# A change to a kernel

A Trainium2 kernel in raw Bass. Each change is traced through the code before it is run; then its result is given, and at the end why.

## The inputs

From the reference program:

~~~python
D_MODEL = 1024
BATCH = 1
SEQ = 256
DEPTH = 2
ATTN_WIDTH = D_MODEL // 2
HEAD_DIM = 64
N_ATTN_HEADS = ATTN_WIDTH // HEAD_DIM
DILATED_PATTERNS = ((128, 1), (512, 4), (2048, 16))
REL_BUCKETS = 32
REL_MAX_DISTANCE = 1024
SSM_WIDTH = D_MODEL - ATTN_WIDTH
SSM_GROUP = 16
SSM_GROUPS = SSM_WIDTH // SSM_GROUP
SSM_STATE = 64
STEP_MIN = 1e-3
STEP_MAX = 1e-1
PEER_HEADS = 8
PEER_KEYS = 128
PEER_EXPERTS = PEER_KEYS * PEER_KEYS
PEER_QUERY_DIM = 128
PEER_TOPK = 16
PEER_CHUNK = 128
EPS = 1e-6
NEG_INF = -1e30
kernel_name = "hybrid_dilated_attn_s5_peer_encoder"
_drawn_inputs = setup_inputs
def setup_inputs(seed: int = 0) -> dict:
    key = jax.random.key(seed)
    ks = jax.random.split(key, 24)
    f32 = jnp.float32
    def nrm(k, shape, scale):
        return jax.random.normal(k, shape, f32) * scale
    mix_in = 3 * ATTN_WIDTH + SSM_WIDTH
    ssm_shape = (DEPTH, 2, SSM_GROUPS, SSM_STATE)
    return {
        "x": nrm(ks[0], (BATCH, SEQ, D_MODEL), 1.0),
        "w_in": nrm(ks[1], (DEPTH, D_MODEL, mix_in), D_MODEL ** -0.5),
        "w_out": nrm(ks[2], (DEPTH, D_MODEL, D_MODEL), D_MODEL ** -0.5),
        "rel_bias": nrm(ks[3], (REL_BUCKETS, N_ATTN_HEADS), 0.5),
        "g_attn": 1.0 + nrm(ks[4], (DEPTH, ATTN_WIDTH), 0.05),
        "g_ssm": 1.0 + nrm(ks[5], (DEPTH, SSM_WIDTH), 0.05),
        "norm_mix": 1.0 + nrm(ks[6], (DEPTH, D_MODEL), 0.05),
        "norm_ffn": 1.0 + nrm(ks[7], (DEPTH, D_MODEL), 0.05),
        "lam_re": -0.5 + nrm(ks[8], ssm_shape, 0.01),
        "lam_im": math.pi * jnp.arange(SSM_STATE, dtype=f32) + nrm(ks[9], ssm_shape, 0.01),
        "log_step": jax.random.uniform(ks[10], (DEPTH, 2, SSM_GROUPS), f32,
                                       minval=math.log(STEP_MIN), maxval=math.log(STEP_MAX)),
        "b_re": nrm(ks[11], (DEPTH, 2, SSM_GROUPS, SSM_STATE, SSM_GROUP), (2 * SSM_GROUP) ** -0.5),
        "b_im": nrm(ks[12], (DEPTH, 2, SSM_GROUPS, SSM_STATE, SSM_GROUP), (2 * SSM_GROUP) ** -0.5),
        "c_re": nrm(ks[13], (DEPTH, 2, SSM_GROUPS, SSM_GROUP, SSM_STATE), (2 * SSM_STATE) ** -0.5),
        "c_im": nrm(ks[14], (DEPTH, 2, SSM_GROUPS, SSM_GROUP, SSM_STATE), (2 * SSM_STATE) ** -0.5),
        "d_skip": nrm(ks[15], (DEPTH, SSM_WIDTH), 1.0),
        "w_glu": nrm(ks[16], (DEPTH, SSM_WIDTH, 2 * SSM_WIDTH), SSM_WIDTH ** -0.5),
        "w_query": nrm(ks[17], (DEPTH, D_MODEL, PEER_HEADS * PEER_QUERY_DIM), D_MODEL ** -0.5),
        "sub_keys": nrm(ks[18], (DEPTH, 2, PEER_HEADS, PEER_KEYS, PEER_QUERY_DIM // 2),
                         (PEER_QUERY_DIM // 2) ** -0.5),
        "expert_u": nrm(ks[19], (DEPTH, PEER_EXPERTS, D_MODEL), D_MODEL ** -0.5),
        "expert_v": nrm(ks[20], (DEPTH, PEER_EXPERTS, D_MODEL), PEER_HEADS ** -0.5),
        "norm_final": 1.0 + nrm(ks[21], (D_MODEL,), 0.05),
    }
def setup_inputs(seed=0):
    import zlib
    import numpy as np
    out = dict(_drawn_inputs(seed))
    spreads = {}
    factors = {}
    for name, (base, spread) in spreads.items():
        noise = np.random.default_rng([zlib.crc32(name.encode()), seed]).standard_normal(out[name].shape)
        drawn = base * np.exp(spread * noise) if base else spread * noise
        out[name] = __import__('jax').numpy.asarray(drawn.astype(out[name].dtype))
    for name, factor in factors.items():
        out[name] = (out[name] * factor).astype(out[name].dtype)
    return out
~~~

## The kernel

This version passes the check below. Parts that the changes do not touch are left out, as marked.

~~~python
import concourse.bass as bass
from concourse import mybir
from contextlib import ExitStack
F32 = mybir.dt.float32
F32R = mybir.dt.float32r
U32 = mybir.dt.uint32
ALU = mybir.AluOpType
ACT = mybir.ActivationFunctionType
AX = mybir.AxisListType
P = 128
D = 1024
S = 256
DEPTH = 2
AW = 512
HD = 64
NH = 8
NQ = 4
DC = D // P
TT = S // P
NT = 8
# ... lines 21 to 25 left out
ROUND = 12582912.0
# ... lines 27 to 34 left out
TOEP = 2 * S
# ... lines 36 to 39 left out
SLOTS = 6
# ... lines 41 to 59 left out
def encoder(nc, x, w_in, w_out, w_glu, w_query, keys, expert_u, expert_v, rel_bias, gains,
            norm_final, ssm_par, ssm_b, ssm_c, consts, bucket_rows, out):
    ctx = ExitStack()
    with ctx:
        def sb(name, shape, dt=F32):
            return ctx.enter_context(nc.sbuf_tensor(name, shape, dt))
        def sem(name):
            return ctx.enter_context(nc.semaphore(name))
        cst = sb("cst", [P, NCONST])
        ident, antiident, iota = cst[:, 0:P], cst[:, P:2 * P], cst[:, 2 * P:3 * P]
        steps_ab = cst[:, 3 * P:3 * P + 32]
        iota16 = cst[:, 2 * P:2 * P + TOPK]
        gain = sb("gain", [P, 28])
        g_mix, g_ffn, g_cat, d_skip = gain[:, 0:8], gain[:, 8:16], gain[:, 16:24], gain[:, 24:28]
        tiny = sb("tiny", [P, 5])
        eps_c, half_pi_c, one_c, quarter_c, half_c = (tiny[:, i:i + 1] for i in range(5))
# ... lines 76 to 99 left out
        arena = sb("arena", [P, PK * S])
        gates = arena[:, :].rearrange("p (c t) -> p c t", t=S)
        at = [0]
        def take(words):
            at[0] += words
            assert at[0] <= PK * S
            return arena[:, at[0] - words:at[0]]
        xs_f = take(TT * D)
        xs = xs_f.rearrange("p (a n) -> p a n", a=TT)
        angle = take(NQ * NT * 32).rearrange("p (n j) -> p n j", j=32)
        par = take(3 * 32).rearrange("p (k n) -> p k n", k=3)
        sm = take(24 * 32).rearrange("p (k n) -> p k n", k=24)
        PAR_READ = -(-at[0] // S)
        c_low_f = take(3 * 2 * NT * 32)
        c_half = [f.rearrange("p (j n m) -> p j n m", j=3, n=2 * NT) for f in (c_low_f, side[:, :])]
        bias_at = at[0]
        bias_f = take(NH * 3 * P)
        bias = bias_f.rearrange("p (h n) -> p h n", h=NH)
# ... lines 118 to 121 left out
        raw_at = at[0]
# ... lines 123 to 126 left out
        attn_f = take(TT * AW)
        attn = attn_f.rearrange("p (a n) -> p a n", a=TT)
        C_RAW = NQ * NT * 2 * 32
        C_TMP = 2 * 2 * NT * 32
# ... lines 131 to 134 left out
        turn_f = take(SLOTS * 2 * S)
        state = turn_f.rearrange("p (s r t) -> p s r t", s=SLOTS, r=2)
        turn2 = take(2 * 2 * S).rearrange("p (s r t) -> p s r t", s=2, r=2)
# ... lines 138 to 144 left out
        w_out_sb = arena[:, big:big + DC * D].rearrange("p (k n) -> p k n", k=DC)
        xn = arena[:, big + DC * D:big + DC * D + TT * D].rearrange("p (a n) -> p a n", a=TT)
        GFIN_READ = -(-(at[0] + D) // S)
# ... lines 148 to 158 stand in the diff
        hT_f = take(DC * S)
        hT = hT_f.rearrange("p (k t) -> p k t", k=DC)
        mixn = hT_f.rearrange("p (a n) -> p a n", a=TT)
        wq_slot = [f.rearrange("p (k n) -> p k n", k=DC) for f in (attn_f, slots)]
        key_slot = v_sb
        at[0] = big
        assert big + DC * D + TT * D >= EARLY * S
        def again(words):
# ... lines 167 to 185 left out
        assert at[0] <= stat_end - 32
        xb = xs
        gfin = b_f[:, 0:D]
        rows_sb = sel_T[0:33, 0:2, :].rearrange("p k t -> p (k t)")
# ... lines 190 to 205 stand in the diff
            return sum(n % NT not in DVE_TILES for n in range(m))
        ps = ctx.enter_context(nc.psum_tensor("ps", [P, 8, 512], F32))
        toep_d = nc.dram_tensor("toep_scratch", [NH, TOEP], F32, kind="Internal")
# ... lines 209 to 215 stand in the diff
        s_toep_sb = sem("s_toep_sb")
        s_toep_d = sem("s_toep_d")
        s_gain = sem("s_gain")
        s_par = sem("s_par")
        s_bias = sem("s_bias")
        s_layer = sem("s_layer")
        s_xsum = sem("s_xsum")
        s_rms = sem("s_rms")
        s_rstd = sem("s_rstd")
        s_xn = sem("s_xn")
        s_tr = sem("s_tr")
        s_hT = sem("s_hT")
# ... lines 228 to 230 left out
        s_coef = sem("s_coef")
        s_w_free = sem("s_w_free")
        s_w_u = sem("s_w_u")
        s_w_qk = sem("s_w_qk")
# ... lines 235 to 240 stand in the diff
        s_v_sb = sem("s_v_sb")
        s_turns = sem("s_turns")
        s_turn_read = sem("s_turn_read")
        s_tab = sem("s_tab")
        s_c = sem("s_c")
        s_bu = sem("s_bu")
        s_pp = sem("s_pp")
# ... lines 248 to 314 left out
        def over(ap, n):
            return ap.unsqueeze(1).broadcast_to([ap.shape[0], n, ap.shape[1]])
        @block.sync
        def _(sp):
# ... lines 319 to 325 stand in the diff
            overlap = bass.AP(toep_d, 0, [[1, P], [TOEP, NH], [1, 3 * P]])
            def load_u(l, c, s):
# ... lines 328 to 336 left out
            def load_c(l, at_raw):
                sp.dma_start(arena[:, at_raw:at_raw + C_RAW].rearrange("p (q w) -> p q w", q=NQ),
                             ssm_c[bass.ds(l * NQ, NQ), :, :].rearrange("q p w -> p q w")).then_inc(s_c_ld, 16)
            def load_b(it, half):
                sp.wait_ge(s_bu, NT * it + 4 + 4 * half)
                n = NT * P
                sp.dma_start(b_f[:, half * n:(half + 1) * n],
                             ssm_b[bass.ds(it, 1), :, half * n:(half + 1) * n].rearrange("o p n -> (o p) n"))\
                    .then_inc(s_b_ld[half], 16)
            def first_load(l, part):
                if part == 0:
                    load_w(l * NQ, 3, 1, s_w_u)
                elif part == 1:
                    load_w(l * NQ, 0, 2, s_w_qk)
                elif part == 2:
                    load_w(l * NQ, 2, 1, s_w_v)
# ... lines 353 to 360 stand in the diff
            def layer(l, more):
                sp.wait_ge(s_layer, 1 + l)
                with sp.Fori(0, NQ - 1) as q:
# ... lines 364 to 430 left out
                sp.dma_start(h_raw, hT).then_inc(s_hraw, 16)
# ... lines 432 to 468 left out
                load_c(l + 1 if more else l, raw_at)
                with sp.Fori(0, (WIDE - WIDE_AHEAD - 2) // 2 - 1) as i:
                    late_loads(i + 1)
                for c in range(PK - WIDE_AHEAD, PK):
                    next_v(c, c % 2)
                if not more:
# ... lines 475 to 483 stand in the diff
            for a in range(TT):
                sp.wait_ge(s_fin, a + 1)
                sp.dma_start(out[a * P:(a + 1) * P, :], xn[:, a, :]).then_inc(s_out, 16)
# ... lines 487 to 495 stand in the diff
                for c in range(DC):
                    m = pe.transpose(ps[:, 2 * a + c // 4, (c % 4) * P:(c % 4 + 1) * P],
                                     src[:, a, c * P:(c + 1) * P], ident)
                    if c % 4 == 3:
                        m.then_inc(sem_done, 1)
# ... lines 501 to 509 stand in the diff
                def project(q, kind, lo, hi):
                    it = l * NQ + q
# ... lines 512 to 532 left out
                def b_pair(q, p):
                    it, half = l * NQ + q, p // 2
                    if p % 2 == 0:
                        pe.wait_ge(s_b_ld[half], 16 * (it + 1))
# ... lines 537 to 546 left out
                def c_product(q, n, j, src):
                    k, o = n % 4, n // 4 * S
                    kind, part = ((0, 0), (2, 1), (1, 1), (2, 0))[j]
                    return pe.matmul(ps[32 * k:32 * k + 32, 7, o:o + S], c_of(q, kind, n), src[:, part, :],
                                     start=(j == 0), stop=(j == 3))
                def c_pair(q, p):
                    it = l * NQ + q
                    if p == 0:
                        pe.wait_ge(s_ysum, 1 + it)
                        pe.wait_ge(s_c, 2 * l + q // 2 + 1)
# ... lines 557 to 613 left out
                def attention(q, s, late):
                    if (s, late) == (0, True):
                        if q == 0:
                            pe.wait_ge(s_bias, 16 * (l + 1))
# ... lines 618 to 631 left out
                pe.wait_ge(s_hT, (2 * l + 1) * 4)
# ... lines 633 to 707 left out
                def first_query(a):
                    pe.wait_ge(s_hT, (2 * l + 1) * 4 + 2 * a + 2)
# ... lines 710 to 842 left out
                with pe.Fori(0, (WIDE - WIDE_AHEAD) // 4) as i:
                    for j in range(4):
                        c = i * 4 + j + WIDE_AT
                        down(c, j % 2)
                        pe.wait_ge(s_pre_late, l * WIDE + i * 4 + j + 1)
# ... lines 848 to 853 stand in the diff
            AHEAD_HALF = (0, 1, 0, 1, 0, 1, 0, 1)
            def fenced(func=ACT.Copy):
                act.activation(fence[0:1, 0:1], fence[0:1, 1:2], func)
            def table_of(func):
                act.drain()
                act.activation(fence[0:1, 0:1], fence[0:1, 1:2], func)
            def step_sizes(l):
                act.wait_ge(s_par, 16 * (l + 1))
                act.activation(sm[:, 0, :], par[:, 2, :], ACT.Exp).then_inc(s_p1, 1)
            def step_powers(l):
                act.wait_ge(s_p2, l + 1)
                act.activation(sm[:, 3, :], sm[:, 2, :], ACT.Exp)
                act.activation(sm[:, 9, :], sm[:, 7, :], ACT.Sin, scale=TWO_PI_BELOW)
                act.activation(sm[:, 8, :], sm[:, 7, :], ACT.Abs)
                act.drain()
                act.activation(sm[:, 10, :], sm[:, 8, :], ACT.Sin, scale=-TWO_PI_BELOW, bias=half_pi_c)\
# ... lines 870 to 891 stand in the diff
                    both = tab[:, :, tiles, :].rearrange("p s n t -> p s (n t)")
# ... lines 893 to 898 left out
                    act.activation(both[:, 0, :], ps[:, TURN_BANK, :], ACT.Abs, bias=quarter_c).then_inc(s_turn_read, 1)
# ... lines 900 to 902 left out
                    act.activation(both, both, ACT.Sin, scale=-TWO_PI_BELOW, bias=half_pi_c).then_inc(s_tab, 1)
# ... lines 904 to 910 left out
                def copy_qk(q):
                    act.wait_ge(s_proj, 3 + 3 * (l * NQ + q) + 2)
                    act.activation(qT, ps[:, 1, 0:S], ACT.Copy, scale=HD ** -0.5)
                    act.activation(kT, ps[:, 1, S:2 * S], ACT.Copy).then_inc(s_qk_sb, 1)
# ... lines 915 to 919 left out
                def exps(q, head):
                    act.wait_ge(s_max, (l * NQ + q) * 2 + head + 1)
                    for a in range(TT):
                        s = 2 * head + a
                        m = act.activation(probs[:, s, :], ps[:, SCORE_BANK[head], a * S:(a + 1) * S], ACT.Exp,
                                           bias=stat[:, 8 + s:9 + s], accum_out=stat[:, 12 + s:13 + s])
# ... lines 926 to 930 left out
                def gelu_y(q):
# ... lines 932 to 934 left out
                    act.activation(yT[:, q, :], ysum[:, 1, :], ACT.Gelu).then_inc(s_yT, 1)
                angles(0)
                copy_u(0)
                angles(1)
# ... lines 939 to 945 stand in the diff
                    if more:
# ... lines 947 to 966 left out
                act.activation(stat[:, 20:22], stat[:, 16:18], ACT.Sqrt, bias=eps_c, scale=1.0 / AW)\
                    .then_inc(s_rms, 1)
# ... lines 969 to 978 left out
                act.activation(stat[:, 22:24], stat[:, 18:20], ACT.Sqrt, bias=eps_c, scale=1.0 / AW)\
                    .then_inc(s_rms, 1)
                def high_u(c, s, nth):
                    act.wait_ge(s_u_ld[s], 16 * (l * U_LD[s] + WIDE_LD[s] + nth + 1))
                    act.wait_ge(s_u_mm, 2 + l * PK + c - 1)
                    act.activation(u_hl[s][:, 0, :, :], u_raw[s][:, :, :], ACT.Copy).then_inc(s_u_hi, 1)
                def high_early(c, k, nth, free=True):
# ... lines 986 to 991 left out
                    act.activation(early_hl[k][:, 0, :, :], early_raw[k].rearrange("p (k n) -> p k n", k=DC),
                                   ACT.Copy).then_inc(s_u_hi, 1)
# ... lines 994 to 997 left out
                for a in range(TT):
# ... lines 999 to 1001 left out
                    act.activation(stat[:, 2 + a:3 + a], stat[:, a:a + 1], ACT.Sqrt, bias=eps_c,
                                   scale=1.0 / D).then_inc(s_rms, 1)
                    act.wait_ge(s_hT, (2 * l + 1) * 4 + 2 * a + 2)
                    act.activation(h_hl[:, 0, :, a * P:(a + 1) * P], hT[:, :, a * P:(a + 1) * P], ACT.Copy)\
                        .then_inc(s_hhi, 1)
                def high_v(c, s, raw, signal, nth):
                    act.wait_ge(signal, 16 * nth)
                    act.wait_ge(s_v_mm, 2 + l * PK + c - 1)
                    act.activation(v_hl[s][:, 0, :], raw, ACT.Copy).then_inc(s_v_hi, 1)
# ... lines 1011 to 1023 left out
                def copy_q(h, bank=6):
                    act.wait_ge(s_q, l * PH + h + 1)
                    act.activation(qh, ps[:, bank, 0:S], ACT.Copy).then_inc(s_qh, 1)
# ... lines 1027 to 1055 left out
                act.activation(sel_T[:, 2, :], ps[:, 3, 0:S], ACT.Copy).then_inc(s_selT, 1)
# ... lines 1057 to 1076 left out
                for t in range(N_BATCH):
# ... lines 1078 to 1084 left out
                    act.activation(gates[:, EARLY:PK, t * HOT:(t + 1) * HOT],
                                   ps[:, t % GATE_BANKS, :].rearrange("p (t c) -> p c t", c=PK)[:, EARLY:PK, :],
                                   ACT.Copy).then_inc(s_gates, 1)
# ... lines 1088 to 1115 left out
                with act.Fori(0, (WIDE - WIDE_AHEAD) // 4) as i:
# ... lines 1117 to 1120 left out
                for j in range(WIDE_AHEAD):
                    n = WIDE - WIDE_AHEAD + j
# ... lines 1123 to 1137 stand in the diff
            dve.memset(fence[:, :], 0.0)
            dve.memset(eps_c, EPS)
# ... lines 1140 to 1150 left out
            dve.sem_inc(s_xsum, TT)
# ... lines 1152 to 1157 left out
            def tt(o, a, b, op):
                return dve.tensor_tensor(o, a, b, op)
# ... lines 1160 to 1168 stand in the diff
                tt(sig, lr, step, ALU.mult)
                dve.drain()
                dve.tensor_scalar(turns, theta, INV_TWO_PI, None, ALU.mult)
                dve.drain()
                dve.tensor_scalar(whole, turns, ROUND, ROUND, ALU.add, ALU.subtract)
                dve.drain()
                dve.scalar_tensor_tensor(theta, whole, -TWO_PI_A, theta, ALU.mult, ALU.add)
                dve.drain()
                dve.scalar_tensor_tensor(theta, whole, -TWO_PI_B, theta, ALU.mult, ALU.add)
                dve.drain()
                dve.tensor_scalar(sm[:, 6, :], theta, INV_TWO_PI, None, ALU.mult)
                dve.drain()
# ... lines 1181 to 1243 stand in the diff
                    dve.drain()
                    dve.tensor_scalar(xn[:, a, :], xs[:, a, :], stat[:, 4 + a:5 + a], None, ALU.mult)\
                        .then_inc(s_xn, 1)
                def gained(dst, a, g, transposed, count, done):
                    for j in range(2):
                        dve.wait_ge(transposed, count + 2 * a + j + 1)
# ... lines 1250 to 1260 stand in the diff
                    shape = [P, 2, 16, 16]
                    a_part = some[:, :, 0:16].unsqueeze(3).broadcast_to(shape)
                    if g < FIRST_PAIRS:
                        b_some = some[:, :, 16:32]
                    else:
                        o = n_all + (g - FIRST_PAIRS) * 32
                        b_some = ps[:, MAG_BANK, o:o + 32].rearrange("p (n b) -> p n b", n=2)
                    b_part = b_some.unsqueeze(2).broadcast_to(shape)
# ... lines 1269 to 1275 left out
                def turn_in(q, n):
# ... lines 1277 to 1285 left out
                    if n in DVE_TILES:
# ... lines 1287 to 1289 left out
                        tt(z[:, 1, :], z[:, 1, :], bu[:, 0, :], ALU.subtract).then_inc(s_pp, 1)
                    else:
# ... lines 1292 to 1294 left out
                        tt(turn2[:, s, :, :], bu, two(0, n), ALU.mult).then_inc(s_pp, 1)
                def scan(q, n):
# ... lines 1297 to 1303 left out
                    for r in range(2):
                        dve.tensor_tensor_scan(z[:, r, :], r_all, z[:, r, :], 0.0,
                                               ALU.mult, ALU.add).then_inc(s_state, 1)
# ... lines 1307 to 1320 left out
                def y_sum(q):
                    it = l * NQ + q
                    dve.wait_ge(s_y, SLOTS + (it + 1) * NT)
                    dve.scalar_tensor_tensor(ysum[:, 0, :], u_all[:, q, 0, :], d_skip[:, q:q + 1], ps[:, 7, 0:S],
                                             ALU.mult, ALU.add)
                    dve.drain()
                    dve.wait_ge(s_yT, 1 + it)
                    tt(ysum[:, 1, :], ysum[:, 0, :], ps[:, 7, S:2 * S][:, ::-1], ALU.add).then_inc(s_ysum, 1)
# ... lines 1329 to 1346 stand in the diff
                        y_sum(q - 1)
                    scan(q, 2 * s)
# ... lines 1349 to 1358 left out
                dve.wait_ge(s_rms, 6 * l + 3)
# ... lines 1360 to 1365 left out
                def mixed(a, j, bank):
                    dve.wait_ge(s_mixtr, 4 * l + 2 * j + a + 1)
                    tt(mixT[:, 4 * j:4 * j + 4, a * P:(a + 1) * P], ps[:, bank, :].rearrange("p (c t) -> p c t", c=4),
                       g_cat[:, 4 * j:4 * j + 4].unsqueeze(2).broadcast_to([P, 4, P]), ALU.mult).then_inc(s_mixT, 1)
# ... lines 1370 to 1372 left out
                def add_x(a, half):
                    dve.wait_ge(s_wo, 4 * l + 2 * a + half + 1)
# ... lines 1375 to 1387 left out
                dve.wait_ge(s_rms, 6 * l + 4)
# ... lines 1389 to 1500 left out
                def weights_early(c, s):
# ... lines 1502 to 1505 left out
                    tt(w_hl[s][:, 1, :], g, w_hl[s][:, 0, :].bitcast(F32), ALU.subtract).then_inc(s_wt, 1)
# ... lines 1507 to 1528 left out
                def pre_wide(n, s, bank):
                    dve.wait_ge(s_wt, l * PK + WIDE_AT + n - 1)
                    dve.wait_ge(s_u_mm, 2 + l * PK + WIDE_AT + n + 1)
                    dve.tensor_reduce(act_w[:, s, :], ps[:, bank, :].rearrange("p (r t) -> p t r", r=2), AX.X, ALU.add)                        .then_inc(s_pre_late, 1)
                for j in range(AHEAD):
# ... lines 1534 to 1536 left out
                        low_u(WIDE_AT + j // 2, j // 2 % 2)
                    if j >= AHEAD - 2:
# ... lines 1539 to 1545 stand in the diff
                    weights(c, j % 2)
# ... lines 1547 to 1549 left out
                with dve.Fori(0, ANGLES_AT) as i:
# ... lines 1551 to 1562 left out
                dve.wait_ge(s_c, 2 * (l + 2))
                for a in range(TT):
# ... lines 1565 to 1568 left out
                    for half in range(2):
                        o = xs[:, a, half * 512:(half + 1) * 512]
                        m = tt(o, o, ps[:, 2 * a + half, :], ALU.add)
                        if half and a + 1 < TT:
                            m.then_inc(s_xsum, 1)
                m.then_inc(s_xsum, 1)
                dve.wait_ge(s_xsum, (l + 2) * TT)
                dve.memset(fence[:, 2:3], 0.0).then_inc(s_layer, 1)
            dve.wait_ge(s_gfin, 16)
            for a in range(TT):
                dve.wait_ge(s_rms, 6 * DEPTH + a + 1)
                dve.reciprocal(stat[:, 4 + a:5 + a], stat[:, 2 + a:3 + a])
                dve.drain()
                dve.scalar_tensor_tensor(xn[:, a, :], xs[:, a, :], stat[:, 4 + a:5 + a], gfin,
                                         ALU.mult, ALU.mult).then_inc(s_fin, 1)
        @block.gpsimd
        def _(pool):
            def tt(o, a, b, op):
                return pool.tensor_tensor(o, a, b, op)
            def low_early(l, c, k):
# ... lines 1589 to 1618 stand in the diff
                    tt(z[:, 0, :], z[:, 0, :], turn2[:, s, 1, :], ALU.add)
                    tt(z[:, 1, :], z[:, 1, :], turn2[:, s, 0, :], ALU.subtract).then_inc(s_drive, 1)
                def turn_out(q, n):
# ... lines 1622 to 1624 left out
                    tt(outc[n % 4], state[:, (q * NT + n) % SLOTS, :, :], over(tab[:, 1, n, :], 2), ALU.mult)\
# ... lines 1626 to 1632 left out
                pool.wait_ge(s_toep_d, 16)
                for g in range(NQ * PAIRS):
                    q, s = divmod(g, PAIRS)
                    if g + 1 < NQ * PAIRS:
                        for n in range((g + 1) % PAIRS * 2, (g + 1) % PAIRS * 2 + 2):
                            if n not in DVE_TILES:
# ... lines 1639 to 1644 stand in the diff
                for j in range(FREE_AHEAD):
                    low_early(l, EARLY + j, j)
                pool.wait_ge(s_selT, l + 1)
                for t in range(N_BATCH):
                    pool.wait_ge(s_hot1, l * N_BATCH + t + 1)
                    tt(hot1[t % BATCHES], hot1[t % BATCHES], sel_T[:, 2, t * HOT:(t + 1) * HOT].unsqueeze(2)
# ... lines 1651 to 1657 stand in the diff
    import concourse.bacc as bacc
    from concourse.bass_utils import run_bass_kernel_spmd
    f32 = np.float32
    L = DEPTH
    def lay(a, shape, perm, to):
        return np.ascontiguousarray(np.asarray(a).reshape(shape).transpose(perm).reshape(to))
    def columns(a, n):
        return np.asarray(a).reshape(L, n, P).transpose(0, 2, 1)
# ... lines 1666 to 1670 left out
    a_u = lay(expert_u, (L, PK, PK, DC, P), (0, 1, 4, 3, 2), (L * PK, P, DC * P))
    a_v = lay(expert_v, (L, PK, PK, D), (0, 1, 2, 3), (L * PK, PK, D))
    a_gain = np.ascontiguousarray(np.concatenate(
        [columns(norm_mix, 8), columns(norm_ffn, 8), columns(g_attn, 4), columns(g_ssm, 4),
         columns(d_skip, 4)], axis=2))
    def per_state(a):
        return np.asarray(a).reshape(L, 2, NQ, 4, 2, 64).transpose(0, 4, 5, 2, 1, 3).reshape(L, P, 32)
# ... lines 1678 to 1691 stand in the diff
    a_const[:, 0:P] = np.eye(P)
    a_const[:, P:2 * P] = np.eye(P)[::-1]
    a_const[:, 2 * P:3 * P] = np.arange(P)
    a_const[:, 3 * P:3 * P + 16] = 16 * np.arange(16)
    a_const[:, 3 * P + 16:] = np.arange(16)
    delta = np.arange(TOEP) - (S - 1)
    n = np.abs(delta)
# ... lines 1699 to 1719 left out
~~~

## The check

Each version is built for the chip and then run in the instruction-level simulator with its race detector on. The run must end, and the outputs must be finite and agree with the reference within bounds. A version can fail by a data race, a semaphore race, a deadlock, NaN or inf, wrong values, a read of memory that it has not written, or a refusal by the build. The simulator fills memory that was never written with NaN and refuses most reads of bytes that still belong to an earlier tile. The race detector takes semaphore waits and drains, with what follows from them, as order. Queue order serves between TensorE's matmuls and transposes, except in the row-tile case below; on another engine it does not order a compute instruction's write after an earlier compute instruction's read, whatever the distance. It also counts as data races, when nothing orders them, two engines on one PSUM bank and 32-partition quadrant, reads included; two matmuls from different row tiles of one tiling mode into one bank and quadrant; and two Pool instructions in which different Q7 cores both read or both write the same 16 partitions, the cores being counted from each operand's start partition. A wait on an engine's compute instruction covers its earlier compute instructions. Most reads of SBUF or PSUM bytes last written under another tensor's name are refused, padding included.

## Change 1, to the kernel above

~~~diff
--- before.py
+++ after.py
@@ -148,11 +148,12 @@
         b_f = take(NT * 2 * P)
         b_sb = b_f.rearrange("p (n r m) -> p n r m", n=NT, r=2)
         mixT = b_f.rearrange("p (k t) -> p k t", k=DC)
-        first_c = at[0]
         probs_f = take(4 * S)
+        c_raw_first = probs_f.rearrange("p (q r n m) -> p q r n m", q=2, r=2, n=NT)
         probs = probs_f.rearrange("p (s t) -> p s t", s=4)
         pT = take(2 * S).rearrange("p (s a t) -> p s a t", s=2, a=TT)
-        yT = take(4 * S).rearrange("p (k t) -> p k t", k=4)
+        yT_f = take(4 * S)
+        yT = yT_f.rearrange("p (k t) -> p k t", k=4)
         ysum = take(2 * S).rearrange("p (s t) -> p s t", s=2)
         stat = take(32)
         stat_end = at[0]
@@ -190,16 +191,16 @@
         rel_sb = sel_T[0:33, 2, 0:NH]
         toep_sb = act_w[0:NH, :, :].rearrange("p k t -> p (k t)")
         def c_raw_at(o):
-            return arena[:, o:o + C_RAW].rearrange("p (n r m) -> p n r m", n=NQ * NT, r=2)
+            return arena[:, o:o + C_RAW].rearrange("p (q r n m) -> p q r n m", q=NQ, r=2, n=NT)
         def c_tmp_at(o):
-            return arena[:, o:o + C_TMP].rearrange("p (j n m) -> p j n m", j=2, n=2 * NT)
+            return arena[:, o:o + C_TMP]
         def c_of(q, kind, n):
             return c_half[q // 2][:, kind, q % 2 * NT + n, :]
         SCORE_BANK = (2, 4)
         MAG_BANK = 3
         WIDE_BANK = (6, 7, 4, 5)
         TURN_BANK = 0
-        FIRST_PAIRS = 3
+        FIRST_PAIRS = 4
         DVE_TILES = (1, 3, 5)
         POOL_TILES = NQ * (NT - len(DVE_TILES))
         def pool_drives(m):
@@ -209,7 +210,7 @@
         x_d = nc.dram_tensor("x_scratch", [P, TT * D], F32, kind="Internal")
         s_const = sem("s_const")
         s_memset = sem("s_memset")
-        s_xin = sem("s_xin")
+        s_xin = [sem(f"s_xin{a}") for a in range(TT)]
         s_rel = sem("s_rel")
         s_relones = sem("s_relones")
         s_toep_mm = sem("s_toep_mm")
@@ -235,6 +236,7 @@
         s_w_v = sem("s_w_v")
         s_b_ld = [sem(f"s_b_ld{i}") for i in range(2)]
         s_c_ld = sem("s_c_ld")
+        s_c_late = sem("s_c_late")
         s_proj = sem("s_proj")
         s_u_sb = sem("s_u_sb")
         s_qk_sb = sem("s_qk_sb")
@@ -319,7 +321,8 @@
             sp.dma_start(par, ssm_par[0:1, :, :, :].rearrange("o p k n -> (o p) k n")).then_inc(s_par, 16)
             sp.dma_start(cst[:, :], consts).then_inc(s_const, 16)
             for a in range(TT):
-                sp.dma_start(xs[:, a, :], x[a * P:(a + 1) * P, :]).then_inc(s_xin, 16)
+                sp.dma_start(xs[:, a, :], x[a * P:(a + 1) * P, :]).then_inc(s_xin[a], 16)
+            sp.dma_start(gain[:, :], gains[0:1, :, :].rearrange("o p n -> (o p) n")).then_inc(s_gain, 16)
             sp.wait_ge(s_relones, 1)
             sp.dma_start(rel_sb[0:32, :], rel_bias).then_inc(s_rel, 16)
             sp.dma_start(rows_sb, bucket_rows).then_inc(s_rel, 16)
@@ -353,8 +356,10 @@
                 else:
                     sp.dma_start(gain[:, :], gains[bass.ds(l, 1), :, :].rearrange("o p n -> (o p) n"))\
                         .then_inc(s_gain, 16)
-                    sp.wait_ge(s_toep_d, 16)
-                    sp.dma_start(bias, overlap).then_inc(s_bias, 16)
+                    load_bias()
+            def load_bias():
+                sp.wait_ge(s_toep_d, 16)
+                sp.dma_start(bias, overlap).then_inc(s_bias, 16)
             def load_par(l):
                 sp.dma_start(par, ssm_par[bass.ds(l, 1), :, :, :].rearrange("o p k n -> (o p) k n"))\
                     .then_inc(s_par, 16)
@@ -475,9 +480,16 @@
                     sp.wait_ge(s_wt, l * PK + GFIN_READ)
                     sp.dma_start(gfin, norm_final.partition_broadcast(P)).then_inc(s_gfin, 16)
             first_load(0, 0)
-            load_c(0, first_c)
-            for part in range(1, 4):
-                first_load(0, part)
+            sp.dma_start(c_raw_first.rearrange("p q r n m -> p q (r n m)"),
+                         ssm_c[0:2, :, :].rearrange("q p w -> p q w")).then_inc(s_c_ld, 16)
+            first_load(0, 1)
+            first_load(0, 2)
+            sp.wait_ge(s_toep_mm, 1)
+            for q in range(2, NQ):
+                sp.dma_start(c_half[1][:, 0:2, (q - 2) * NT:(q - 1) * NT, :].rearrange("p r n m -> p r (n m)"),
+                             ssm_c[q:q + 1, :, :].rearrange("o p w -> (o p) w").rearrange("p (r w) -> p r w", r=2))\
+                    .then_inc(s_c_late, 16)
+            load_bias()
             with sp.Fori(0, DEPTH - 1) as l:
                 layer(l, True)
             layer(DEPTH - 1, False)
@@ -487,9 +499,6 @@
             sp.wait_ge(s_out, 16 * TT)
         @block.tensor
         def _(pe):
-            pe.wait_ge(s_const, 16)
-            pe.wait_ge(s_rel, 32)
-            pe.matmul(ps[0:NH, 0, :], rel_sb, rows_sb, start=True, stop=True).then_inc(s_toep_mm, 1)
             AHEAD_BANK = (6, 6, 7, 7, 4, 4, 5, 5)
             AHEAD_HALF = (0, 1, 0, 1, 0, 1, 0, 1)
             def transposes(src, a, sem_done):
@@ -501,9 +510,11 @@
             def keep_busy(n, bank):
                 for _ in range(n):
                     pe.matmul(ps[:, bank, 0:S], ident, cst[:, 0:S], start=True, stop=True)
+            pe.wait_ge(s_const, 16)
+            keep_busy(8, 7)
+            pe.wait_ge(s_rel, 32)
+            pe.matmul(ps[0:NH, 4, :], rel_sb, rows_sb, start=True, stop=True).then_inc(s_toep_mm, 1)
             with pe.Fori(0, DEPTH) as l:
-                pe.wait_ge(s_toep_sb, 1)
-                keep_busy(10, 7)
                 for a in range(TT):
                     pe.wait_ge(s_xn, 4 * l + a + 1)
                     transposes(xn, a, s_tr)
@@ -848,6 +859,7 @@
                         up_wide(c + WIDE_AHEAD, early_hl[j % 2], AHEAD_BANK[2 * j])
                 for c in range(PK - WIDE_AHEAD, PK):
                     down(c, c % 2, last=(c == PK - 1))
+                keep_busy(10, 7)
         @block.scalar
         def _(act):
             AHEAD_BANK = (6, 6, 7, 7, 4, 4, 5, 5)
@@ -870,22 +882,25 @@
                     .then_inc(s_p3, 1)
             act.wait_ge(s_memset, 1)
             step_sizes(0)
+            def squares(src, n, j, scratch):
+                return act.activation(scratch[:, 0:n], src, ACT.Square, accum_out=stat[:, j:j + 1])
+            def row_norm(a):
+                squares(xs[:, a, :], D, a, turn_f)
+                act.drain()
+                act.activation(stat[:, 2 + a:3 + a], stat[:, a:a + 1], ACT.Sqrt, bias=eps_c,
+                               scale=1.0 / D).then_inc(s_rms, 1)
+            table_of(ACT.Sqrt)
+            for a in range(TT):
+                act.drain()
+                act.wait_ge(s_xin[a], 16)
+                row_norm(a)
+            act.drain()
             step_powers(0)
             act.wait_ge(s_toep_mm, 1)
-            act.activation(toep_sb, ps[0:NH, 0, :], ACT.Copy).then_inc(s_toep_sb, 1)
+            act.activation(toep_sb, ps[0:NH, 4, :], ACT.Copy).then_inc(s_toep_sb, 1)
             act.wait_ge(s_toep_sb, 1)
             act.dma_start(toep_d.ap(), toep_sb).then_inc(s_toep_d, 16)
-            def squares(src, n, j, scratch):
-                return act.activation(scratch[:, 0:n], src, ACT.Square, accum_out=stat[:, j:j + 1])
             with act.Fori(0, DEPTH) as l:
-                table_of(ACT.Sqrt)
-                for a in range(TT):
-                    act.wait_ge(s_xsum, l * TT + a + 1)
-                    act.wait_ge(s_xin, 16 * (a + 1))
-                    squares(xs[:, a, :], D, a, turn_f)
-                    act.drain()
-                    act.activation(stat[:, 2 + a:3 + a], stat[:, a:a + 1], ACT.Sqrt, bias=eps_c,
-                                   scale=1.0 / D).then_inc(s_rms, 1)
                 table_of(ACT.Sin)
                 def angles(g):
                     tiles = slice(g % PAIRS * 2, g % PAIRS * 2 + 2)
@@ -939,7 +954,7 @@
                 angles(2)
                 copy_qk(0)
                 copy_v(0)
-                act.wait_ge(s_c, 2 * (l + 1))
+                act.wait_ge(s_c, 2 * l + 1)
                 for q in range(NQ):
                     more = q + 1 < NQ
                     angles(q * PAIRS + 3)
@@ -1123,15 +1138,11 @@
                     late_v(WIDE_AT + n, j % 2, AHEAD // 2 + n // 2)
                     if j < 2:
                         gelu_wide(n + 2, j % 2)
-            table_of(ACT.Sqrt)
-            for a in range(TT):
-                act.wait_ge(s_xsum, DEPTH * TT + a + 1)
-                if a:
+                table_of(ACT.Sqrt)
+                for a in range(TT):
                     act.drain()
-                squares(xs[:, a, :], D, a, turn_f)
-                act.drain()
-                act.activation(stat[:, 2 + a:3 + a], stat[:, a:a + 1], ACT.Sqrt, bias=eps_c,
-                               scale=1.0 / D).then_inc(s_rms, 1)
+                    act.wait_ge(s_xsum, (l + 1) * TT + a + 1)
+                    row_norm(a)
         @block.vector
         def _(dve):
             dve.memset(rel_sb, 1.0).then_inc(s_relones, 1)
@@ -1160,9 +1171,6 @@
             lr, li, step = par[:, 0, :], par[:, 1, :], sm[:, 0, :]
             theta, sig, mag, turns, whole, phi = (sm[:, i, :] for i in (1, 2, 3, 4, 5, 7))
             n_all = NQ * NT
-            def wide(i):
-                return sm[:, i, :].unsqueeze(2).broadcast_to([P, n_all, 32])
-            ab = over(steps_ab, n_all)
             def step_angles(l):
                 dve.wait_ge(s_p1, l + 1)
                 tt(theta, li, step, ALU.mult)
@@ -1181,63 +1189,68 @@
                 dve.tensor_scalar(sm[:, 6, :], sm[:, 6, :], 0.5, -0.5, ALU.min, ALU.max)
                 dve.drain()
                 dve.tensor_copy(phi, sm[:, 6, :]).then_inc(s_p2, 1)
-            part_turns = turn2[:, :, :, :].rearrange("p s r t -> p (s r t)").rearrange("p (n j) -> p n j", j=32)
-            def fine_angles(part):
+            late_turns = turn2[:, :, :, :].rearrange("p s r t -> p (s r t)").rearrange("p (n j) -> p n j", j=32)
+            first_turns = attn_f.rearrange("p (n j) -> p n j", j=32)
+            every, first, others = slice(0, n_all), slice(0, NT), slice(NT, n_all)
+            def fine_angles(part, tiles=every, turns_f=late_turns):
+                n = tiles.stop - tiles.start
+                some, part_turns, ab = angle[:, tiles, :], turns_f[:, tiles, :], over(steps_ab, n)
+                def wide(i):
+                    return sm[:, i, tiles].unsqueeze(2).broadcast_to([P, n, 32])
                 dve.drain()
                 if part == 0:
                     dve.tensor_scalar(sm[:, 11, :], sm[:, 6, :], GRID14, GRID14, ALU.add, ALU.subtract)
                     dve.drain()
                     tt(sm[:, 12, :], sm[:, 6, :], sm[:, 11, :], ALU.subtract)
                 if part == 1:
-                    tt(angle, wide(11), ab, ALU.mult)
+                    tt(some, wide(11), ab, ALU.mult)
                 if part in (2, 6):
-                    dve.tensor_scalar(part_turns, angle, ROUND, ROUND, ALU.add, ALU.subtract)
+                    dve.tensor_scalar(part_turns, some, ROUND, ROUND, ALU.add, ALU.subtract)
                 if part in (3, 7):
-                    tt(angle, angle, part_turns, ALU.subtract)
+                    tt(some, some, part_turns, ALU.subtract)
                 if part == 4:
                     tt(part_turns, wide(12), ab, ALU.mult)
                 if part == 5:
-                    tt(angle, angle, part_turns, ALU.add)
+                    tt(some, some, part_turns, ALU.add)
             sin, cos = sm[:, 9, :], sm[:, 10, :]
-            re, im, den, tmp = (sm[:, i, :] for i in (13, 14, 15, 16))
-            f_re, f_im, nf_re, nf_im = (sm[:, i, :] for i in (17, 18, 19, 20))
+            re, im, den, tmp, re_by, im_by = (sm[:, i, :] for i in (13, 14, 15, 16, 21, 22))
+            f_re, f_im, nf_re, nf_im, cross = (sm[:, i, :] for i in (17, 18, 19, 20, 23))
+            def divisors(l):
+                dve.wait_ge(s_par, 16 * (l + 1))
+                tt(den, lr, lr, ALU.mult)
+                tt(tmp, li, li, ALU.mult)
+                dve.drain()
+                tt(den, den, tmp, ALU.add)
+                dve.drain()
+                dve.reciprocal(den, den)
+                dve.drain()
+                tt(re_by, lr, den, ALU.mult)
+                tt(im_by, li, den, ALU.mult)
             def coefficients(l, part):
+                dve.drain()
                 if part == 0:
-                    dve.drain()
                     dve.wait_ge(s_p3, l + 1)
                     tt(re, mag, cos, ALU.mult)
                     tt(im, mag, sin, ALU.mult)
-                    tt(den, lr, lr, ALU.mult)
-                    tt(tmp, li, li, ALU.mult)
                     dve.drain()
                     dve.tensor_scalar(re, re, -1.0, None, ALU.add)
-                    tt(den, den, tmp, ALU.add)
                 if part == 1:
-                    dve.drain()
-                    dve.reciprocal(den, den)
-                    tt(f_re, re, lr, ALU.mult)
-                    tt(tmp, im, li, ALU.mult)
+                    tt(f_re, re, re_by, ALU.mult)
+                    tt(tmp, im, im_by, ALU.mult)
+                    tt(cross, im, re_by, ALU.mult)
+                    tt(den, re, im_by, ALU.mult)
                     dve.drain()
                     tt(f_re, f_re, tmp, ALU.add)
-                    tt(f_im, im, lr, ALU.mult)
-                    dve.drain()
-                    tt(tmp, re, li, ALU.mult)
-                if part == 2:
-                    dve.drain()
-                    tt(f_im, f_im, tmp, ALU.subtract)
-                    tt(f_re, f_re, den, ALU.mult)
-                    dve.drain()
-                    tt(f_im, f_im, den, ALU.mult)
-                    dve.tensor_scalar(nf_re, f_re, -1.0, None, ALU.mult)
-                    dve.drain()
-                    dve.tensor_scalar(nf_im, f_im, -1.0, None, ALU.mult).then_inc(s_coef, 1)
+                    tt(f_im, cross, den, ALU.subtract)
+                    tt(nf_im, den, cross, ALU.subtract)
+                    dve.drain()
+                    dve.tensor_scalar(nf_re, f_re, -1.0, None, ALU.mult).then_inc(s_coef, 1)
+            divisors(0)
             dve.wait_ge(s_const, 16)
             step_angles(0)
-            for part in range(8):
-                fine_angles(part)
-            for part in range(3):
-                coefficients(0, part)
-            with dve.Fori(0, DEPTH) as l:
+            fine_angles(0)
+            fine_angles(1, first)
+            for l in range(DEPTH):
                 def normed(a, count):
                     dve.wait_ge(s_rms, count)
                     dve.reciprocal(stat[:, 4 + a:5 + a], stat[:, 2 + a:3 + a])
@@ -1250,11 +1263,19 @@
                         tt(dst[:, 4 * j:4 * j + 4, a * P:(a + 1) * P],
                            ps[:, 2 * a + j, :].rearrange("p (c t) -> p c t", c=4),
                            g[:, 4 * j:4 * j + 4].unsqueeze(2).broadcast_to([P, 4, P]), ALU.mult).then_inc(done, 1)
-                for a in range(TT):
-                    normed(a, 6 * l + a + 1)
+                def first_angles(parts, tiles):
+                    if l == 0:
+                        for part in parts:
+                            fine_angles(part, tiles, first_turns)
+                normed(0, 6 * l + 1)
+                first_angles((2,), first)
+                normed(1, 6 * l + 2)
+                first_angles((3, 4), first)
                 dve.wait_ge(s_gain, 16 * (l + 1))
-                for a in range(TT):
-                    gained(hT, a, g_mix, s_tr, 8 * l, s_hT)
+                gained(hT, 0, g_mix, s_tr, 8 * l, s_hT)
+                first_angles((5,), first)
+                gained(hT, 1, g_mix, s_tr, 8 * l, s_hT)
+                first_angles((6, 7), first)
                 def block_turns(g):
                     q, p = divmod(g, PAIRS)
                     some = angle[:, q * NT + 2 * p:q * NT + 2 * p + 2, :]
@@ -1329,18 +1350,26 @@
                 dve.wait_ge(s_tr, 8 * l + 4)
                 dve.memset(fence[:, 2:3], 0.0)
                 block_turns(0)
+                if l == 0:
+                    coefficients(0, 0)
+                    coefficients(0, 1)
                 block_turns(1)
                 dve.wait_ge(s_p3, l + 1)
                 dve.tensor_copy(ps[:, MAG_BANK, 0:n_all], mag)
+                first_angles((1,), others)
                 turn_in(0, 0)
                 turn_in(0, 1)
                 block_turns(2)
+                first_angles((2, 3), others)
                 for g in range(NQ * PAIRS):
                     q, s = divmod(g, PAIRS)
                     if g + 1 < NQ * PAIRS:
                         for j in range(2):
                             turn_in((g + 1) // PAIRS, (g + 1) % PAIRS * 2 + j)
                     if g == 0:
+                        first_angles((4, 5, 6, 7), others)
+                    if g == 1:
+                        dve.drain()
                         dve.tensor_copy(ps[:, MAG_BANK, n_all:n_all + (NQ * NT - 2 * FIRST_PAIRS) * 16]
                                         .rearrange("p (n b) -> p n b", b=16), angle[:, 2 * FIRST_PAIRS:, 16:32])
                     if q and s == 1:
@@ -1539,7 +1568,9 @@
                         pre_wide(j - AHEAD + 2, j % 2, WIDE_BANK[j - AHEAD + 2])
                     if j == 1:
                         step_angles(l + 1)
-                    if j in (5, 6, 7):
+                    if j == 3:
+                        divisors(l + 1)
+                    if j in (5, 6):
                         coefficients(l + 1, j - 5)
                 def late_block(i, j):
                     c = i * 4 + j + WIDE_AT
@@ -1589,30 +1620,40 @@
                 pool.wait_ge(s_u_hi, l * SPLIT + c + 1)
                 tt(early_hl[k][:, 1, :, :], early_raw[k].rearrange("p (k n) -> p k n", k=DC),
                    early_hl[k][:, 0, :, :].bitcast(F32), ALU.subtract).then_inc(s_u_lo, 1)
-            def c_terms(l, raw, tmp):
+            def c_ready(l):
                 pool.wait_ge(s_coef, l + 1)
                 pool.wait_ge(s_c_ld, 16 * (l + 1))
                 tt(fence[:, 3:4], fence[:, 4:5], fence[:, 4:5], ALU.add)
-                for half in range(2):
-                    tiles = slice(half * 2 * NT, (half + 1) * 2 * NT)
-                    def f(i):
-                        return sm[:, i, tiles].unsqueeze(2).broadcast_to([P, 2 * NT, 32])
-                    cre, cim, c = raw[:, tiles, 0, :], raw[:, tiles, 1, :], c_half[half]
-                    pool.drain()
-                    tt(tmp[:, 0, :, :], cre, f(17), ALU.mult)
-                    tt(tmp[:, 1, :, :], cim, f(18), ALU.mult)
-                    pool.drain()
-                    tt(c[:, 0, :, :], tmp[:, 0, :, :], tmp[:, 1, :, :], ALU.subtract)
-                    tt(c[:, 1, :, :], tmp[:, 1, :, :], tmp[:, 0, :, :], ALU.subtract)
-                    pool.drain()
-                    tt(tmp[:, 0, :, :], cre, f(20), ALU.mult)
-                    tt(tmp[:, 1, :, :], cim, f(19), ALU.mult)
-                    pool.drain()
-                    tt(c[:, 2, :, :], tmp[:, 0, :, :], tmp[:, 1, :, :], ALU.add).then_inc(s_c, 1)
+            def c_terms(q, nq, part, cre, cim, words):
+                n = nq * NT
+                tmp = words[:, 0:2 * n * 32].rearrange("p (j q n m) -> p j q n m", j=2, q=nq, n=NT)
+                c = c_half[q // 2][:, :, q % 2 * NT:q % 2 * NT + n, :].rearrange("p j (q n) m -> p j q n m", q=nq)
+                def f(i):
+                    return sm[:, i, q * NT:q * NT + n].rearrange("p (q n) -> p q n", q=nq).unsqueeze(3)\
+                        .broadcast_to([P, nq, NT, 32])
+                pool.drain()
+                if part == 0:
+                    tt(tmp[:, 0, :, :, :], cre, f(20), ALU.mult)
+                    tt(tmp[:, 1, :, :, :], cim, f(19), ALU.mult)
+                if part == 1:
+                    tt(c[:, 2, :, :, :], tmp[:, 0, :, :, :], tmp[:, 1, :, :, :], ALU.add)
+                if part == 2:
+                    tt(tmp[:, 0, :, :, :], cre, f(17), ALU.mult)
+                    tt(tmp[:, 1, :, :, :], cim, f(18), ALU.mult)
+                if part == 3:
+                    tt(c[:, 0, :, :, :], tmp[:, 0, :, :, :], tmp[:, 1, :, :, :], ALU.subtract)
+                    m = tt(c[:, 1, :, :, :], tmp[:, 1, :, :, :], tmp[:, 0, :, :, :], ALU.subtract)
+                    if q + nq in (2, NQ):
+                        m.then_inc(s_c, 1)
+            def c_terms_late(q, part):
+                raw = c_half[1][:, :, (q - 2) * NT:(q - 1) * NT, :].rearrange("p j (q n) m -> p j q n m", q=1)
+                c_terms(q, 1, part, raw[:, 0, :, :, :], raw[:, 1, :, :, :], yT_f[:, 2 * S:4 * S])
             pool.wait_ge(s_memset, 1)
             pool.wait_ge(s_toep_mm, 1)
-            c_terms(0, c_raw_at(first_c), c_tmp_at(first_c + C_RAW))
-            with pool.Fori(0, DEPTH) as l:
+            c_ready(0)
+            for part in range(4):
+                c_terms(0, 2, part, c_raw_first[:, :, 0, :, :], c_raw_first[:, :, 1, :, :], yT_f)
+            for l in range(DEPTH):
                 def drives(q, n):
                     s, it, z = n % 2, l * NQ + q, state[:, (q * NT + n) % SLOTS, :, :]
                     pool.wait_ge(s_pp, 2 + it * NT + n + 1)
@@ -1639,6 +1680,10 @@
                                 drives((g + 1) // PAIRS, n)
                     for j in range(2):
                         turn_out(q, 2 * s + j)
+                    if l == 0 and g == 0:
+                        pool.wait_ge(s_c_late, 32)
+                    if l == 0 and g < 8:
+                        c_terms_late(2 + g // 4, g % 4)
                 with pool.Fori(0, EARLY_LD) as i:
                     for k in range(4):
                         low_early(l, i * 4 + k, k)
@@ -1651,7 +1696,11 @@
                        .broadcast_to([P, HOT, PK]), ALU.mult).then_inc(s_gated, 1)
                 pool.drain()
                 pool.wait_ge(s_wt, l * PK + TMP_READ)
-                c_terms(l + 1, c_raw_at(raw_at), c_tmp_at(raw_at + 4 * S + TT * P + TT * AW))
+                c_ready(l + 1)
+                raw, words = c_raw_at(raw_at), c_tmp_at(raw_at + 4 * S + TT * P + TT * AW)
+                for q in range(0, NQ, 2):
+                    for part in range(4):
+                        c_terms(q, 2, part, raw[:, q:q + 2, 0, :, :], raw[:, q:q + 2, 1, :, :], words)
 def kernel(x, w_in, w_out, rel_bias, g_attn, g_ssm, norm_mix, norm_ffn, lam_re, lam_im, log_step,
            b_re, b_im, c_re, c_im, d_skip, w_glu, w_query, sub_keys, expert_u, expert_v, norm_final):
     import numpy as np
@@ -1678,14 +1727,14 @@
     steps = np.broadcast_to(np.asarray(log_step)[..., None], (L, 2, 32, 64))
     a_par = np.ascontiguousarray(np.stack([per_state(lam_re), per_state(lam_im), per_state(steps)], axis=2))
     a_b = np.zeros((L, NQ, 4, 2, 16, 2, 4, 2, 2, 64), f32)
-    a_c = np.zeros((L, NQ, 2, 64, 2, 4, 2, 2, 16), f32)
+    a_c = np.zeros((L, NQ, 2, 64, 2, 2, 4, 2, 16), f32)
     for r, (b, c) in enumerate(((b_re, c_re), (b_im, c_im))):
         b = np.asarray(b).reshape(L, 2, NQ, 4, 2, 64, 16)
         c = np.asarray(c).reshape(L, 2, NQ, 4, 2, 16, 64)
         for k in range(4):
             for g in range(2):
                 a_b[:, :, k, g, :, :, k, r, g, :] = b[:, :, :, k, g].transpose(0, 2, 4, 1, 3)
-                a_c[:, :, g, :, :, k, r, g, :] = c[:, :, :, k, g].transpose(0, 2, 4, 1, 3)
+                a_c[:, :, g, :, r, :, k, g, :] = c[:, :, :, k, g].transpose(0, 2, 4, 1, 3)
     a_b = a_b.reshape(L * NQ, P, NT * 2 * P)
     a_c = a_c.reshape(L * NQ, P, NT * 2 * 32)
     a_const = np.zeros((P, NCONST), f32)
~~~

### Trace

1. Hunks in order.
- `c_raw_first` views `probs_f`, `yT_f` names the words behind `yT`, and `first_c` goes.
- Raw C changes from `(n r m)` to `(q r n m)`; `FIRST_PAIRS` goes 3 to 4; `s_xin` becomes a list; `s_c_late` is new.
- SP: an early gain load, `load_bias` split out, C of q 0 and 1 into `c_raw_first`, and C of q 2 and 3 into `c_half[1]` after `s_toep_mm`.
- PE: the toeplitz matmul moves to bank 4, the `s_toep_sb` wait goes, and `keep_busy` moves.
- ACT: `row_norm` runs before the loop and at each layer's end; the `s_c` wait drops to `2 * l + 1`.
- DVE: an unrolled layer loop, `fine_angles` in tile ranges with `attn_f` scratch, new `divisors`, two coefficient parts, and `sm` rows 21 to 23.
- Pool: `c_terms` in four parts, `c_terms_late`, and an unrolled loop.
- Host: the `a_c` layout.

2. Sizes. `probs_f` has 4*256 = 1024 words, and the view is 2*2*8*32 = 1024. The first `c_terms` has n = 16, so tmp takes 1024 words, exactly `yT_f`. The late one has n = 8 and takes 512, exactly `yT_f[:, 2S:4S]`. The old use covered 2048 + 1024 = 3072 words, the sum of probs, pT, yT and ysum (1024+512+1024+512), so no new bytes are touched there. `sm` has 24 rows and row 23 is the last.

3. C layout. `a_c[:, :, g, :, r, :, k, g, :]` has shape (L, NQ, 64, 2, 16), as has the transposed source. A row flattens to r, then (direction, k) = n, then (g, 16) = m. That matches `"p (q r n m)"`, the `r=2` split in the late DMA, and `c_raw_first[:, :, 0, :, :]`. The Pool operands have a partition dim and three free dims, with innermost step 0 only on `f(i)`.

4. Does `s_c` still count right? In layer 0, `c_terms(0, 2, 3, ...)` has q+nq = 2 and increments to 1. Late q = 2 gives 3, no increment. Late q = 3 gives 4, so the count becomes 2, at g = 7. The tail gives two more, 4. PE waits `2 * l + q // 2 + 1`: 1 for q = 0 and 1, 2 for q = 2. DVE waits 4 at the end of layer 0. Layer 1 ends at 6, and DVE's wait is 6. `s_c_ld` reaches 16, 32, 48 as `c_ready` asks.

5. Is ACT's weaker wait enough for probs? At l = 0, `s_c` ≥ 1 follows every Pool read of `c_raw_first`, because part 3 comes after part 2 and a drain. At l = 1 ACT waits 3, but `row_norm` first waited on `s_xsum` 3, and DVE raises that after `dve.wait_ge(s_c, 2 * (l + 2))` = 4. The tail's use of `tab` as words is ordered with the later writes in `angles` by the same link.

6. Late C in place. At g = 0..3 q = 2 runs parts 0..3, at g = 4..7 q = 3. Part 1 writes only kind 2; kinds 0 and 1 hold the raw halves until part 3. Each part begins with `pool.drain()`. Both DMAs are covered by `s_c_late` ≥ 32, the whole total. Its scratch is `yT[:, 2:4]`; `gelu_y(2)` follows `s_ysum`, which follows `s_y`, which follows PE's wait for `s_c` ≥ 2, so that write comes later.

7. Can the late DMA hit toeplitz data? `toep_sb` is read by a DMA after `s_toep_mm`. The old Pool code wrote both `c_half` regions behind only `s_toep_mm` as well, so the overwritten range and the ordering are unchanged. The skill's DMA page requires a full count for landed data; Pool takes it.

8. Norm chain. Each `s_xin[a]` gets one DMA and is awaited at 16. `s_rms` gets 2 up front, then 3 to 6 in the layer, then 7 and 8 at its end; DVE waits 1, 2, then 7, 8, then 13, 14. `s_xsum` starts at TT = 2; layer 0's end waits 3 and 4, layer 1's 5 and 6. The second squares rewrites `turn_f` after `act.drain()`.

9. Does the earlier norm lose an order against the toeplitz operands? ACT formerly waited `s_toep_mm` before the squares and so before `s_rms`; now `turn_f` and, through `s_rms`, `xn` and `attn_f` can be written while PE still reads `rel_sb` and `rows_sb` in `sel_T`. `sel_T` is placed in left-out lines. The printed lines neither show an overlap nor exclude one. This stays a risk.

10. PSUM. The toeplitz result is in bank 4; ACT copies it before `copy_u` and `copy_qk`. Scores need q and k from ACT, hence come after. The transposes use banks 0 to 3, so the removed `s_toep_sb` wait is not needed for them. The banks of the first projections are partly left out; q and k use bank 1. The final `keep_busy(10, 7)` follows the last `down`, whose weights depend on every `pre_wide` read. The opening one meets an unused bank.

11. Angles. `fine_angles(0)` makes rows 11 and 12 for all 32 tiles; parts 1 to 7 on tiles 0:8 complete before `block_turns(0)`. Pairs 0 to 3 are those tiles, matching `FIRST_PAIRS = 4`. The rest runs 1, then 2 and 3, then 4 to 7 at g = 0. At g = 1 a drain precedes the copy of `angle[:, 8:, 16:32]`, 24*16 = 384 words behind 32, total 416 of 512. Pair 4 reads offset 32. All parts drain first.

12. Is part 7's write drained before `block_turns(0)` reads it? Between stand a wait on `s_tr` and a fence memset, neither an order for `angle`. The VectorE page says queue order alone does not make such a read safe. Before, coefficients' drains stood between. The body of `block_turns` is left out at 1269 to 1275, where its own drain may stand; this cannot be settled.

13. Is `attn_f` free as scratch? The last reader is part 7 at g = 0. Attention output for q = 0 needs maxima that DVE signals through `s_max`; their place in the loop is left out, though the first block holds only turn work in what is printed.

14. Coefficients. `divisors` gives lr/|λ|² and li/|λ|². Then f_re = re·re_by + im·im_by and f_im = im·re_by − re·im_by, with nf_im its negation. That equals the old formula. `den` is reused after a drain. The last op increments `s_coef`. For the next layer, `divisors(l+1)` waits `s_par`, whose load follows the gate reads.

15. Liveness. Pool waits `s_coef`, raised by DVE after `s_p3`, which ACT raises before its loop after `s_p2` and `s_xin`. DVE reaches `coefficients(0, ...)` after `s_tr`; PE needs `s_rel`, `s_xn`. SP issued the rel and gain loads earlier and holds only on `s_toep_mm` and `s_toep_d`, neither depending on SP's later work. `s_gain` is 16 for l = 0, 32 for l = 1. No cycle.

16. Weighing. Counts, layouts and formulas agree. The open places are step 12's drain and step 9's placement, both in unseen lines, and either would be a data race. The riskiest new access that can be settled is the in-place C of q 2 and 3, closed by `pool.wait_ge(s_c_late, 32)` and the drain in each part. The forecast is a pass, with a data race as the main alternative.

Verdict before the run: it passes the check (chance of passing: 70 in 100).

### Result

The version passed the check.

## Why change 1 passed

A near version failed with a data race:

~~~text
RaceCondition: Single-core race (core 0)
WRITE(arena) without proper synchronization with prior op READ(arena) which is Pool instruction #14, but this WRITE is only synchronized with Pool instructions through #4.
Prior Instruction I-9036 :  PL TensorTensor wait:S[s_pp]>=3 out=[dt.float32@arena_set+19040:[[32768, 128], [1, 256]]] in=[dt.float32@arena_set+19040:[[32768, 128], [1, 256]], dt.float32@arena_set+22368:[[32768, 128], [1, 256]]] op=AluOpType.add 
[cut]
~~~

From that version to this one:

~~~diff
--- before.py
+++ after.py
@@ -1190,7 +1190,8 @@
                 dve.drain()
                 dve.tensor_copy(phi, sm[:, 6, :]).then_inc(s_p2, 1)
-            turns_f = turn2[:, :, :, :].rearrange("p s r t -> p (s r t)").rearrange("p (n j) -> p n j", j=32)
+            late_turns = turn2[:, :, :, :].rearrange("p s r t -> p (s r t)").rearrange("p (n j) -> p n j", j=32)
+            first_turns = attn_f.rearrange("p (n j) -> p n j", j=32)
             every, first, others = slice(0, n_all), slice(0, NT), slice(NT, n_all)
-            def fine_angles(part, tiles=every):
+            def fine_angles(part, tiles=every, turns_f=late_turns):
                 n = tiles.stop - tiles.start
                 some, part_turns, ab = angle[:, tiles, :], turns_f[:, tiles, :], over(steps_ab, n)
@@ -1266,5 +1267,5 @@
                     if l == 0:
                         for part in parts:
-                            fine_angles(part, tiles)
+                            fine_angles(part, tiles, first_turns)
                 normed(0, 6 * l + 1)
                 first_angles((2,), first)
~~~

The easiest place to break was the scratch for the angles of `others`. The parts that use that scratch (2 to 7) are now issued after `turn_in(0, 0)`, which fills `turn2`, while Pool's `drives` may still be reading it.

The line that keeps this right is `fine_angles(part, tiles, first_turns)`, with `first_turns` a view of `attn_f`. It has TT * AW = 1024 words, exactly 32 tiles of 32.

The near version used `turn2` for every range. The message names the earlier read: I-9036, a Pool add waiting for `s_pp` >= 3, in place at 19040 and reading 256 words at 22368. With `state` starting at 19040 and 6 * 2 * 256 = 3072 words long, `turn2` starts at 22112, so 22368 is `turn2[:, 0, 1, :]`, the first line of `drives(0, 0)`. Tiles 8 to 31 of the old scratch were words 256 to 1023 of `turn2`, which cover it.

The racing write is likely part 2 of `first_angles((2, 3), others)`. `dve.drain()` orders only DVE, and the message puts the write behind Pool's #4, not #14. The rule, from the check, is that only waits, drains and what follows from them order two engines.

The default `late_turns` still serves calls in left-out lines. That attention output reaches `attn_f` later also rests on left-out lines and this pass.

On a chip. No chip run of this version is shown, and a pass in the simulator leaves that open.

The trace in hindsight. The forecast was right, but the trace did not name the deciding risk. Step 13 asked only whether `attn_f` was free and never set it against Pool's reads of `turn2`; step 16 ranked the in-place C load highest instead.

Step 7 is false in "behind only `s_toep_mm`": the old Pool code also waited for `s_memset`, `s_coef` and `s_c_ld`, and the late load is now an SP DMA without those waits, so the ordering is not "unchanged".

Steps 9, 10, 12 and 13 rested on left-out lines. The pass settles for the simulator that the toeplitz operands, the banks, the read of `angle` in `block_turns(0)` and the scratch in `attn_f` do not race; it does not show which unseen line orders them or keeps them apart.

To carry over. When work that used a shared scratch buffer in a prologue is moved among another engine's reads of that buffer, check each moved write against those reads, since a drain on the writing engine does not order them.
